# A change to a kernel

A Trainium2 kernel in Tile for eight cores. Each change is traced through the code before it is run; then its result is given, and at the end why.

## The inputs

From the reference program:

~~~python
D_MODEL = 1024
BATCH = 1
SEQ = 512
DEPTH = 1
DEC_BATCH = 1
DEC_SEQ = 256
PAST_LEN = 128
D_FF = 2816
D_SSM = D_MODEL // 2
SSM_GROUP = 16
N_SSM_GROUPS = D_SSM // SSM_GROUP
SSM_STATE = 64
N_HEADS = 8
QK_NOPE = 64
QK_ROPE = 32
V_HEAD = 64
D_ATTN = N_HEADS * V_HEAD
Q_RANK = (3 * D_MODEL) // 8
KV_RANK = D_MODEL // 4
D_IN = D_SSM + Q_RANK + KV_RANK + QK_ROPE
D_MIX = D_SSM + D_ATTN
Q_BLOCK = 128
ROPE_THETA = 10000.0
EPS = 1e-6
DT_MIN = 1e-3
DT_MAX = 1e-1
kernel_name = 'hybrid_s5_mla_macaron_encoder'
F32 = jnp.float32
_first_inputs = setup_float32
_narrow_inputs = setup_float32
~~~

The reference program's inputs, by name, type and shape, before any split over the cores:

~~~text
x_prompt: bfloat16 [1, 512, 1024]
x_sample: bfloat16 [1, 256, 1024]
g_ffn1_pre: bfloat16 [1, 1024]
w_ffn1_gate: bfloat16 [1, 1024, 2816]
w_ffn1_up: bfloat16 [1, 1024, 2816]
w_ffn1_down: bfloat16 [1, 2816, 1024]
g_ffn1_post: bfloat16 [1, 1024]
g_mix_pre: bfloat16 [1, 1024]
w_in: bfloat16 [1, 1024, 1184]
lam_re_fwd: bfloat16 [1, 32, 64]
lam_im_fwd: bfloat16 [1, 32, 64]
log_dt_fwd: bfloat16 [1, 32]
b_re_fwd: bfloat16 [1, 32, 64, 16]
b_im_fwd: bfloat16 [1, 32, 64, 16]
c_re_fwd: bfloat16 [1, 32, 16, 64]
c_im_fwd: bfloat16 [1, 32, 16, 64]
lam_re_bwd: bfloat16 [1, 32, 64]
lam_im_bwd: bfloat16 [1, 32, 64]
log_dt_bwd: bfloat16 [1, 32]
b_re_bwd: bfloat16 [1, 32, 64, 16]
b_im_bwd: bfloat16 [1, 32, 64, 16]
c_re_bwd: bfloat16 [1, 32, 16, 64]
c_im_bwd: bfloat16 [1, 32, 16, 64]
d_skip: bfloat16 [1, 512]
w_glu: bfloat16 [1, 512, 512]
b_glu: bfloat16 [1, 512]
g_ssm_out: bfloat16 [1, 512]
g_q: bfloat16 [1, 384]
w_uq: bfloat16 [1, 384, 768]
g_kv: bfloat16 [1, 256]
w_ukv: bfloat16 [1, 256, 1024]
g_att_out: bfloat16 [1, 512]
w_out: bfloat16 [1, 1024, 1024]
g_mix_post: bfloat16 [1, 1024]
g_ffn2_pre: bfloat16 [1, 1024]
w_ffn2_gate: bfloat16 [1, 1024, 2816]
w_ffn2_up: bfloat16 [1, 1024, 2816]
w_ffn2_down: bfloat16 [1, 2816, 1024]
g_ffn2_post: bfloat16 [1, 1024]
~~~

## The kernel

This version passes the check below. Parts that the changes do not touch are left out, as marked.

~~~python
import math
import numpy as np
import concourse.bass as bass
from concourse import mybir
from concourse.alu_op_type import AluOpType as OP
BF = mybir.dt.bfloat16
HF = mybir.dt.float16
F32 = mybir.dt.float32
I32 = mybir.dt.int32
AF = mybir.ActivationFunctionType
AX = mybir.AxisListType
GRP = [list(range(8))]
EPS = 1e-6
YS = 1.0 / 16
W8 = ("core_a", "core_b", "hbm")
def input_shard_spec():
    s = {}
    for n in ("1", "2"):
        s[f"w_ffn{n}_gate"] = (None, None, W8)
        s[f"w_ffn{n}_up"] = (None, None, W8)
        s[f"w_ffn{n}_down"] = (None, W8, None)
    for d in ("fwd", "bwd"):
# ... lines 23 to 50 left out
def rev(ap):
    *head, (st, n) = ap.ap
    return bass.AP(ap.tensor, ap.offset + st * (n - 1), [*head, (-st, n)])
def kernel(tc, ins, outs):
    nc = tc.nc
    V, S, T, G, SP = nc.vector, nc.scalar, nc.tensor, nc.gpsimd, nc.sync
# ... lines 57 to 63 left out
    mt[:16, 3] = np.tile(np.eye(16), (1, 8))
# ... lines 65 to 83 left out
    ):
        def sb(name, shape, dt=BF, tag=None):
            return pool.tile(list(shape), dt, name=name, tag=tag or name)
        def ring(tag, shape, dt, bufs):
            return pool.tile(list(shape), dt, name=tag, tag=tag, bufs=bufs)
        def ps(tag, shape=(128, 512), dt=F32):
            return psp.tile(list(shape), dt, name=tag, tag=tag, bufs={"mm": 4, "tp": 2, "acc": 2}[tag])
        def x_rows(t):
            return ins["x_prompt"][0, 128 * t:128 * t + 128, :] if t < 4 else ins["x_sample"][0, 128 * (t - 4):128 * (t - 3), :]
        xall = sb("xall", (128, 6, 1024))
        ident, perm, identh = sb("ident", (128, 128)), sb("perm", (128, 128), HF), sb("identh", (128, 128), HF)
# ... lines 95 to 97 left out
        def gu_tiles(n):
            return sb(f"wg{n}", (128, 8, 352), tag="wg"), sb(f"wu{n}", (128, 8, 352), tag="wu"), sb(f"wd{n}", (128, 3, 1024), tag="wd")
        def gu_loads(n):
            out = []
            for w, s_ in zip(wgu[n], (f"w_ffn{n}_gate", f"w_ffn{n}_up")):
                v = ins[s_][0].rearrange("(k p) f -> p k f", p=128)
                out += [dict(out=w[:, k:k + 4], in_=v[:, k:k + 4]) for k in (0, 4)]
            return out
        def load_dn(n):
            wd, d = wgu[n][2], ins[f"w_ffn{n}_down"][0]
            SP.dma_start(out=wd[:, 0:2], in_=d[0:256, :].rearrange("(m p) n -> p m n", p=128))
            SP.dma_start(out=wd[0:96, 2], in_=d[256:352, :])
        warm = sb("warm", (128, 1), F32)
        G.memset(warm[:], 0.0)
        def table(func):
            S.activation(out=warm[0:1], in_=warm[0:1], func=func)
        table(AF.Silu)
        for t in (0, 1):
            SP.dma_start(out=xall[:, t], in_=x_rows(t))
        G.dma_start(out=gains1[:], in_=ins["g_ffn1_pre"][0].rearrange("(k p) -> k p", p=128))
        SP.dma_start(out=perm[:], in_=perm_d[:, :])
        wgu["1"] = gu_tiles("1")
        early = gu_loads("1")
        for n in range(3):
            SP.dma_start(**early[n])
        SP.dma_start(out=xall[:, 2], in_=x_rows(2))
        SP.dma_start(**early[3])
        SP.dma_start(out=xall[:, 3], in_=x_rows(3))
        SP.dma_start(out=ident[:], in_=ident_d[:, :])
        pid = SP.partition_id()
        prm = sb("prm", (16, 128))
        ldt = sb("ldt", (128, 8))
        b1, cl = sb("b1", (128, 8, 16)), sb("cl", (64, 2, 128))
        mats = sb("mats", (128, 4, 128))
        dT = sb("dT", (16, 4))
        ktn = sb("ktn", (128, 532), F32)
        kt = ktn[:, 0:144].rearrange("p (a b) -> p a b", a=8)
        ncst = ktn[:, 144:532].rearrange("p (a b c) -> p a b c", a=2, b=2)
        for i, nme in enumerate(("lam_re_fwd", "lam_re_bwd", "lam_im_fwd", "lam_im_bwd")):
            SP.dma_start(out=prm[4 * i:4 * i + 4, 0:64], in_=ins[nme][0])
        for di, d in enumerate(("fwd", "bwd")):
            SP.dma_start(out=ldt[:, 4 * di:4 * di + 4], in_=ins[f"log_dt_{d}"][0:1, :].broadcast_to([128, 4]))
        SP.dma_start(out=ktn[:], in_=kt_d[0:1, :].broadcast_to([128, 532]))
        load_dn("1")
        for t in (4, 5):
            SP.dma_start(out=xall[:, t], in_=x_rows(t))
        SP.dma_start(out=mats[:], in_=mats_d[:, :].rearrange("p (a b) -> p a b", a=4))
        for di, d in enumerate(("fwd", "bwd")):
            for h, ri in enumerate(("re", "im")):
                SP.dma_start(out=b1[64 * h:64 * h + 64, 4 * di:4 * di + 4], in_=ins[f"b_{ri}_{d}"][0].rearrange("g p c -> p g c"))
                SP.dma_start(out=cl[:, di, 64 * h:64 * h + 64], in_=ins[f"c_{ri}_{d}"][0].rearrange("g c p -> (g c) p"))
        SP.dma_start(out=sel[:], in_=sel_d[:, :])
        SP.dma_start(out=identh[:], in_=identh_d[:, :])
        GI = {"g_ffn1_pre": 0}
        row = 0
        for nme, cnt in (("g_mix_pre", 8), ("g_ffn2_pre", 8), ("g_ssm_out", 4), ("g_att_out", 4), ("g_q", 3), ("g_kv", 2), ("g_ffn1_post", 8)):
            SP.dma_start(out=gains[row:row + cnt, :], in_=ins[nme][0].rearrange("(k p) -> k p", p=128))
            GI[nme] = row + 8
            row += cnt
        SP.dma_start(out=dT[:], in_=ins["d_skip"][0].rearrange("(g c) -> c g", c=16))
        w_in = sb("w_in", (128, 8, 1184))
        v = ins["w_in"][0].rearrange("(k p) f -> p k f", p=128)
        for k in range(0, 8, 2):
            SP.dma_start(out=w_in[:, k:k + 2], in_=v[:, k:k + 2])
        gb = {}
        for nme in ("g_ffn1_post", "g_mix_post", "g_ffn2_post"):
            gb[nme] = sb(nme, (96, 1024))
            SP.dma_start(out=gb[nme][:], in_=ins[nme][0:1, :].broadcast_to([96, 1024]))
        xown = sb("xown", (96, 1024))
        for t in range(6):
            SP.dma_start(out=xown[16 * t:16 * t + 16, :], in_=x_rows(t).rearrange("(b s j) d -> s b j d", b=2, s=8)[bass.ds(pid, 1)])
        rope = sb("rope", (96, 64), F32)
        SP.dma_start(out=rope[:], in_=rope_d[bass.ds(pid * 96, 96), :])
        w_out = sb("w_out", (128, 8, 1024))
        w_uq, w_ukv = sb("w_uq", (128, 3, 768)), sb("w_ukv", (128, 2, 1024))
        w_glu, bglu = sb("w_glu", (128, 4, 512)), sb("bglu", (1, 512))
        SP.dma_start(out=w_uq[:], in_=ins["w_uq"][0].rearrange("(k p) f -> p k f", p=128))
        SP.dma_start(out=w_ukv[:], in_=ins["w_ukv"][0].rearrange("(k p) f -> p k f", p=128))
        SP.dma_start(out=w_glu[:], in_=ins["w_glu"][0].rearrange("(k p) f -> p k f", p=128))
        SP.dma_start(out=bglu[:], in_=ins["b_glu"][0:1, :])
        def const(name, val, w=1):
            c = sb(name, (128, w), F32)
            G.memset(c[:], val)
            return c
        nhalf = const("nhalf", -0.5)
        ones = sb("ones", (128, 128))
        G.memset(ones[:], 1.0)
        wz = sb("wz", (128, 512))
        V.memset(wz[:], 0.0)
        def warm_pe(n, tag="tp"):
            pp = ps(tag)
            for _ in range(n):
                T.matmul(pp[:], lhsT=wz[:, 0:128], rhs=wz[:], start=True, stop=True)
        warm_pe(11, "mm")
        ec, hpi = const("ec", math.e), const("hpi", math.pi / 2)
        FG = sb("FG", (128, 8, 15, 16), tag="PT")
        G.memset(FG[:, 0:4, 8:15], 0.0)
        G.memset(FG[:, 4:8, 0:7], 0.0)
        gT = sb("gT", (128, 53))
        gY = sb("gY", (128, 8), F32)
        def gcol(nme, n, width, lo=0):
            r = GI[nme] + lo
            return gT[:, r:r + n].unsqueeze(2).broadcast_to([128, n, width])
        def rstd(name, ss, n, P, lo=0, scale=1.0, eps=EPS):
            r = sb(name, (128, 1), F32)
            sl = slice(lo, lo + P)
            G.tensor_scalar(out=r[sl], in0=ss, scalar1=scale / n, scalar2=eps, op0=OP.mult, op1=OP.add)
            G.tensor_tensor(out=r[sl], in0=r[sl], in1=nhalf[sl, 0:1], op=OP.pow)
            return r[sl]
        def sumsq(name, ap, P, lo=0, **kw):
            ss = sb(name, (128, 1), F32)
            sl = slice(lo, lo + P)
            j = ring("junk", (128, 1024), BF, 1)
            S.activation(out=j[sl, 0:ap.shape[-1]], in_=ap, func=AF.Square, accum_out=ss[sl], **kw)
            return ss[sl]
        class Ffn:
            def __init__(self, n, rhs, swap, rsd):
                self.n, self.rhs, self.swap, self.rsd = n, rhs, swap, rsd
                self.D = HF if n == "1" else BF
                self.A = {}
            def gu(self, p, m, mid=None):
                wg, wu, _ = wgu[self.n]
                if m == 0:
                    self.A[p] = ring("A", (128, 3, 256), self.D, 2)
                A = self.A[p]
                ms = 128 if m < 2 else 96
                pg = ps("mm")
                for h, w in enumerate((wg, wu)):
                    if h and mid:
                        mid()
                    for k in range(8):
                        T.matmul(pg[:ms, 256 * h:256 * h + 256], lhsT=w[:, k, 128 * m:128 * m + ms], rhs=self.rhs(p, k), start=k == 0, stop=k == 7)
                sg = ring("sg", (128, 256), F32, 2)
                S.activation(out=sg[:ms], in_=pg[:ms, 0:256], func=AF.Silu)
                if self.swap:
                    V.tensor_tensor(
                        out=A[:ms, m].rearrange("p (t r i) -> p r t i", t=2, r=8),
                        in0=pg[:ms, 256:512].rearrange("p (r t i) -> p r t i", t=2, r=8),
                        in1=sg[:ms].rearrange("p (r t i) -> p r t i", t=2, r=8), op=OP.mult)
                else:
                    V.scalar_tensor_tensor(out=A[:ms, m], in0=pg[:ms, 256:512], scalar=YS, in1=sg[:ms], op0=OP.mult, op1=OP.mult)
            def gu_first(self, hT):
                wg, wu, _ = wgu[self.n]
                A = self.A[0] = ring("A", (128, 3, 256), self.D, 2)
                MS = (128, 128, 96)
                self.pgs = [ps("mm") for _ in MS]
                for t in range(2):
                    for m, ms in enumerate(MS):
# ... lines 246 to 255 left out
            def fin_first(self):
                for m, ms in enumerate((128, 128, 96)):
                    V.scalar_tensor_tensor(out=self.A[0][:ms, m], in0=self.pgs[m][:ms, 256:512], scalar=YS, in1=self.sgs[m][:ms], op0=OP.mult, op1=OP.mult)
            def dn(self, p, last=False, mid=None):
                wd, A = wgu[self.n][2], self.A[p]
                part = sb(f"part{self.n}{p}", (128, 2, 1024), self.D, tag=f"part{p % 2}")
                def mms(pd, t, h, msl):
                    for m in msl:
                        ms = 128 if m < 2 else 96
                        T.matmul(pd[:], lhsT=A[:ms, m, 128 * t:128 * t + 128], rhs=wd[:ms, m, 512 * h:512 * h + 512], start=m == 0, stop=m == 2)
                def evac(pd, t, h):
                    if h == 0:
                        V.tensor_copy(out=part[:, t, 0:512], in_=pd[:])
                    else:
                        S.copy(out=part[:, t, 512:1024], in_=pd[:])
                if last:
                    pds = {}
                    for t, h in ((0, 0), (0, 1), (1, 0)):
                        pds[t, h] = ps("mm")
                        mms(pds[t, h], t, h, (0, 1))
                    if mid:
                        mid()
                    for t in range(2):
                        for h in range(2):
                            if (t, h) in pds:
                                mms(pds[t, h], t, h, (2,))
                            else:
                                pds[t, h] = ps("mm")
                                mms(pds[t, h], t, h, range(3))
                            evac(pds[t, h], t, h)
                        send(self.rsd[:, p, t], part[:, t], "R (S i) n -> S (R i) n", {"S": 8})
                    return
                for t in range(2):
                    for h in range(2):
                        pd = ps("mm")
                        mms(pd, t, h, range(3))
                        evac(pd, t, h)
                send(self.rsd[:, p], part[:], "R (S i) t n -> S (R i) t n", {"S": 8})
            def total(self, accs, p, first, last, tts=(0, 1)):
                for h in range(2):
                    for tt in tts:
                        t = 2 * p + tt
                        T.matmul(accs[h][0:96], lhsT=sel[:, 80 - 16 * t:176 - 16 * t], rhs=self.rsd[:, p, tt, 512 * h:512 * h + 512],
                                 start=first and tt == tts[0], stop=last and tt == tts[-1])
        HI = float(np.float32(6.28125))
        LO = float(2 * math.pi - 6.28125)
        PI = 3.1415925
        Z8 = {}
        def ssm_ops():
# ... lines 305 to 310 left out
            yield
            pp = ps("mm")
            T.matmul(pp[:, 0:16], lhsT=prm[:], rhs=ident[0:16, 0:16], start=True, stop=True)
            V.tensor_copy(out=lri[:], in_=pp[:, 0:16])
# ... lines 315 to 359 left out
            yield
            pp = ps("mm")
            T.matmul(pp[:, 0:128], lhsT=mats[:, 0], rhs=b1[:].rearrange("p g c -> p (g c)"), start=True, stop=True)
            T.matmul(pp[:, 128:256], lhsT=mats[:, 1], rhs=craw[:], start=True, stop=True)
# ... lines 364 to 375 left out
            def outer(eng, out, gs, cr, ci, mr, mi, op, tag):
                t1 = ring("ot1" + tag, (128, 4, 8, 16), F32, 1)
                t2 = ring("ot2" + tag, (128, 4, 8, 16), F32, 1)
                sh = [128, 4, 8, 16]
                eng.tensor_tensor(out=t1[:], in0=cr.unsqueeze(3).broadcast_to(sh), in1=mr.unsqueeze(2).broadcast_to(sh), op=OP.mult)
                eng.tensor_tensor(out=t2[:], in0=ci.unsqueeze(3).broadcast_to(sh), in1=mi.unsqueeze(2).broadcast_to(sh), op=OP.mult)
                eng.tensor_tensor(out=out, in0=t1[:], in1=t2[:], op=op)
            CB, CJ = sb("CB", (128, 8, 8, 16)), sb("CJ", (128, 8, 8, 16))
            gsl = [slice(0, 4), slice(4, 8)]
            def cb(gs):
                outer(G, CB[:, gs], gs, lr[:, gs, 8:16], li[:, gs, 8:16], c12[:, 0, gs], c12[:, 1, gs], OP.add, "g")
            def cj(gs):
                outer(G, CJ[:, gs], gs, lr[:, gs, 8:16], li[:, gs, 8:16], c12[:, 1, gs], c12[:, 0, gs], OP.subtract, "g")
            cb(gsl[0])
            s8 = [sb(f"s8_{i}", (128, 8), F32) for i in range(6)]
            def tt(o, x, y_, op):
                V.tensor_tensor(out=s8[o][:], in0=x, in1=y_, op=op)
# ... lines 393 to 418 left out
            for di, gs in enumerate(gsl):
                ks = slice(0, 8) if di == 0 else slice(7, 15)
                outer(V, FG[:, gs, ks], gs, kkr[:, gs], kki[:, gs], b1[:, gs], b3[:, gs], OP.add, "v")
                (cb if di == 0 else cj)(gsl[1])
                yield
            BT, JT = sb("BT", (128, 8, 128)), sb("JT", (128, 8, 128))
# ... lines 425 to 428 left out
            V.tensor_copy(out=BT[:], in_=pt[:])
            S.copy(out=JT[:, :, 0:64], in_=pt[:, :, 64:128])
            S.mul(out=JT[:, :, 64:128], in_=pt[:, :, 0:64], mul=-1.0)
            cj(gsl[0])
# ... lines 433 to 450 left out
            for g in range(4):
                for j in range(8):
                    for di in range(2):
                        T.matmul(pT[:, g, j], lhsT=FG[:, 4 * di + g, 7 - j:15 - j].rearrange("p k c -> p (k c)"), rhs=c12[:, 0, 4 * di + g], start=di == 0, stop=False)
                    T.matmul(pT[:, g, j], lhsT=ident[:], rhs=dm[:, g, 16 * j:16 * j + 16], start=False, stop=True)
            S.copy(out=Tm[:], in_=pT[:].rearrange("p g j c -> p g (j c)"))
            Z8["Tm"] = Tm
        filler = ssm_ops()
        def fill(n=1):
            for _ in range(n):
                next(filler, None)
        xn, rx, hTs = {}, {}, [sb(f"hT{p}", (128, 8, 2, 128), HF) for p in range(3)]
        def stats(t):
            rx[t] = rstd(f"rx{t}", sumsq(f"sx{t}", xall[:, t], 128), 1024, 128)
        def pow_add(t, a_, b_):
            rx[t] = sb(f"rx{t}", (128, 1), F32)
            if b_ is not None:
                G.tensor_tensor(out=a_, in0=a_, in1=b_, op=OP.add)
            G.tensor_tensor(out=rx[t][:], in0=a_, in1=nhalf[:], op=OP.pow)
            rx[t] = rx[t][:]
        def dsum(t, hs):
            j2, ss1 = sb("junk2", (128, 1024), BF, tag="part0"), sb(f"dx{t}", (128, 1), F32)
            V.tensor_tensor_reduce(out=j2[:, hs], in0=xall[:, t, hs], in1=xall[:, t, hs], scale=1.0 / 1024, scalar=EPS, op0=OP.mult, op1=OP.add, accum_out=ss1[:])
            return ss1[:]
        def scale(t):
            xn[t] = sb(f"xn{t}", (128, 1024), HF, tag=f"xn{t % 2}")
            V.tensor_scalar(out=xn[t][:], in0=xall[:, t], scalar1=rx[t], scalar2=None, op0=OP.mult)
        def trans(t, tag=None):
            h = hTs[t // 2][:, :, t % 2]
            n = 5 if tag else 8
            pt = ps(tag or "tp", (128, n, 128), HF)
            pt2 = ps(tag, (128, 3, 128), HF) if tag else None
            for k in range(8):
                T.transpose(pt[:, k] if k < n else pt2[:, k - n], xn[t][:, 128 * k:128 * k + 128], perm[:])
            V.tensor_tensor(out=h[:, 0:n], in0=pt[:], in1=gcol("g_ffn1_pre", n, 128), op=OP.mult)
            for k in range(n, 8):
                S.activation(out=h[:, k], in_=pt2[:, k - n], func=AF.Copy, scale=gT32[:, k:k + 1])
        for t in range(2):
            s_ = sumsq(f"sx{t}", xall[:, t, 512:1024], 128, scale=1 / 32)
            pow_add(t, dsum(t, slice(0, 512)), s_)
        pt = ps("mm", (128, 64))
        T.matmul(pt[:, 0:8], lhsT=gains1[:], rhs=perm[0:8, 0:8], start=True, stop=True)
        gT32 = sb("gT32", (128, 8), F32)
        V.tensor_copy(out=gT[:, 0:8], in_=pt[:, 0:8])
        scale(0)
        scale(1)
        V.tensor_copy(out=gT32[:], in_=gT[:, 0:8])
        warm_pe(2, "mm")
        trans(0, "tp")
        trans(1, "acc")
        warm_pe(2, "mm")
        f1 = Ffn("1", lambda p, k: hTs[p][:, k].rearrange("p t i -> p (t i)"), False, None)
        f1.gu_first(hTs[0])
        fill()
        pow_add(2, dsum(2, slice(0, 1024)), None)
        stats(3)
        scale(2)
        scale(3)
        f1.fin_first()
        trans(2, "tp")
        trans(3, "acc")
        accs = [ps("acc") for _ in range(2)]
        stats(4)
        stats(5)
        scale(4)
        scale(5)
        rsd1 = sb("rsd1", (128, 3, 2, 1024), HF, tag="xall")
        U, Z = sb("U", (96, 8, 64)), sb("Z", (128, 6, 258), HF)
        ys_, ya = sb("yssm", (96, 8, 64)), sb("yatt", (96, 8, 64))
        coll = tc.collective(replica_groups=GRP, shared_outs=[rsd1[:], U[:], Z[:, :, 0:256], ys_[:], ya[:]], sems=8)
        cc = coll.__enter__()
        sems = list(cc.sems)
        def send(dst, src_, pattern, sizes=None, mode="rearrange", acquire=None):
            sem = sems.pop(0)
            inc = cc.remote_dma_broadcast_einops(dst, src_, remote_sem=sem, sizes=sizes, **{mode: pattern})
            cc.wait_inc(sem, inc, acquire=[dst if acquire is None else acquire])
        f1.rsd = rsd1
        f1.gu(1, 0)
        trans(4)
        trans(5)
        fill(2)
        f1.dn(0)
        fill(2)
        f1.gu(1, 1)
        fill()
        f1.gu(1, 2)
        fill()
        f1.gu(2, 0)
        fill(2)
        f1.dn(1)
        fill()
        f1.gu(2, 1)
        hx = sb("hx", (128, 8, 96), HF, tag="hT0")
        pt = ps("tp", (128, 8, 96), BF)
        for k in range(8):
            T.transpose(pt[:, k], xown[:, 128 * k:128 * k + 128], ident[0:96, 0:96])
        V.tensor_tensor(out=hx[:], in0=pt[:], in1=gcol("g_mix_pre", 8, 96), op=OP.mult)
        cx = sumsq("cx", xown[:], 96, scale=1 / 32)
        G.tensor_scalar(out=cx, in0=cx, scalar1=1.0, scalar2=EPS, op0=OP.mult, op1=OP.add)
        f1.gu(2, 2)
        def early_totals():
            f1.total(accs, 0, True, False)
            f1.total(accs, 1, False, False)
        f1.dn(2, True, early_totals)
        zqk = sb("zqk", (96, 672), F32, tag="part1")
        zu = sb("zu", (96, 2, 512), F32, tag="hT1")
        def z_part(h, lo, w):
            pz = ps("mm")
            for k in range(8):
                T.matmul(pz[0:96, 0:w], lhsT=h[:, k], rhs=w_in[:, k, lo:lo + w], start=k == 0, stop=k == 7)
            return pz
        fill(2)
        S.copy(out=zu[:, 0], in_=z_part(hx, 0, 512)[0:96])
        f1.total(accs, 2, False, True)
        def rstd2(name, halves, g, yg, sl, scale, eps, split):
            ss = []
            for h, y in enumerate(halves):
                if h and split:
                    ss.append(sb(f"{name}1", (128, 1), F32)[sl])
                    j = sb("jf", (96, 512), BF, tag="part1")
                    V.tensor_tensor_reduce(out=j[sl], in0=y, in1=y, scale=scale * scale, scalar=0.0, op0=OP.mult, op1=OP.add, accum_out=ss[1])
                else:
                    ss.append(sumsq(f"{name}{h}", y, sl.stop - sl.start, sl.start, scale=scale))
            for h, y in enumerate(halves):
                V.tensor_tensor(out=yg[sl, 512 * h:512 * h + 512], in0=y, in1=g[sl, 512 * h:512 * h + 512], op=OP.mult)
            r = sb("r" + name, (128, 1), F32)[sl]
            G.tensor_scalar(out=r, in0=ss[0], scalar1=ss[1], scalar2=eps, op0=OP.add, op1=OP.add)
            G.tensor_tensor(out=r, in0=r, in1=nhalf[sl, 0:1], op=OP.pow)
            return r
        def transpose96(src_, n, gname, D=BF, step=4):
            pt = ps("tp", (128, n, 96), D)
            o = sb("T" + (gname or "y"), (128, n, 96), D)
            for lo in range(0, n, step):
                hi = min(n, lo + step)
                for k in range(lo, hi):
                    T.transpose(pt[:, k], src_[:, 128 * k:128 * k + 128], (ident if D == BF else identh)[0:96, 0:96])
                if gname:
                    V.tensor_tensor(out=o[:, lo:hi], in0=pt[:, lo:hi], in1=gcol(gname, hi - lo, 96, lo), op=OP.mult)
                else:
                    V.tensor_copy(out=o[:, lo:hi], in_=pt[:, lo:hi])
            return o
        def dot(name, a_, b_, init):
            o = sb(name, (128, 1), F32)
            j = sb("jd", (96, 1024), BF, tag="part0")
            V.tensor_tensor_reduce(out=j[:, 0:a_.shape[-1]], in0=a_, in1=b_, scale=2.0 / 1024, scalar=init, op0=OP.mult, op1=OP.add, accum_out=o[0:96])
            return o[0:96]
        def rs_of(name, m, v_, eps):
            o = sb(name, (128, 1), F32)[0:96]
            if m is not None:
                G.tensor_scalar(out=o, in0=v_, scalar1=eps, scalar2=m, op0=OP.mult, op1=OP.add)
            G.tensor_tensor(out=o, in0=v_ if m is None else o, in1=nhalf[0:96, 0:1], op=OP.pow)
            return o
        ysb = sb("ysb", (96, 1024), HF, tag="xn1")
        S.copy(out=ysb[:, 0:512], in_=accs[0][0:96])
        V.tensor_copy(out=ysb[:, 512:1024], in_=accs[1][0:96])
        gate = sb("gate", (1, 2), F32)
        SP.dma_start(out=gate[:, 0:1], in_=rsd1[0:1, 2, 1, 0:2].bitcast(F32))
        wgu["2"] = gu_tiles("2")
        for d in gu_loads("2"):
            SP.dma_start(**d)
        load_dn("2")
        pkx = ps("mm")
        def zxk(ks):
            for k in ks:
                T.matmul(pkx[0:96, 0:288], lhsT=hx[:, k], rhs=w_in[:, k, 896:1184], start=k == 0, stop=k == 7)
        zxk(range(2))
        hy = sb("hy", (128, 8, 96), HF, tag="hT2")
        pts = [ps("tp", (128, 4, 96), HF) for _ in range(2)]
        for h in range(2):
            for k in range(4):
                T.transpose(pts[h][:, k], ysb[:, 512 * h + 128 * k:512 * h + 128 * k + 128], identh[0:96, 0:96])
            V.tensor_tensor(out=hy[:, 4 * h:4 * h + 4], in0=pts[h][:], in1=gY[:, 4 * h:4 * h + 4].unsqueeze(2).broadcast_to([128, 4, 96]), op=OP.mult)
            zxk((range(2, 4), range(4, 8))[h])
        r = sb("ra", (128, 1), F32)[0:96]
        sy = sumsq("sa", ysb[:], 96, scale=1 / 16)
        G.tensor_scalar(out=r, in0=sy, scalar1=1.0, scalar2=4 * EPS * YS * YS, op0=OP.mult, op1=OP.add)
        G.tensor_tensor(out=r, in0=r, in1=nhalf[0:96, 0:1], op=OP.pow)
        fill(2)
        yg = sb("yga", (96, 1024), HF, tag="xn0")
        V.tensor_tensor(out=yg[:], in0=ysb[:], in1=gb["g_ffn1_post"][:], op=OP.mult)
        sqy = sumsq("sqy", yg[:], 96, scale=1 / 32)
        pu = z_part(hy, 0, 512)
        S.copy(out=zqk[:, 384:672], in_=pkx[0:96, 0:288])
        S.copy(out=zqk[:, 0:384], in_=z_part(hx, 512, 384)[0:96, 0:384])
        pq = z_part(hy, 512, 384)
        pk = z_part(hy, 896, 288)
        xy = dot("xy", yg[:], xown[:], 0.0)
        vx = sb("vx", (128, 1), F32)[0:96]
        V.tensor_scalar(out=vx, in0=sqy, scalar1=r, scalar2=xy, op0=OP.mult, op1=OP.add)
        V.tensor_scalar(out=vx, in0=vx, scalar1=r, scalar2=cx, op0=OP.mult, op1=OP.add)
        rz = rs_of("rz", None, vx, 0)
        V.scalar_tensor_tensor(out=zu[:, 1], in0=pu[0:96], scalar=r, in1=zu[:, 0], op0=OP.mult, op1=OP.add)
        u = sb("u", (96, 8, 64))
        S.activation(out=u[:].rearrange("p a b -> p (a b)"), in_=zu[:, 1], func=AF.Copy, scale=rz)
        send(U[:], u[:], "R (c j) S f -> S (R c) j f", {"j": 8})
        G.memset(Z[:, :, 256:258], 1.0)
        fill()
        qr, kvr = sb("qr", (96, 384), HF), sb("kvr", (96, 256), HF)
        V.scalar_tensor_tensor(out=qr[:], in0=pq[0:96, 0:384], scalar=r, in1=zqk[:, 0:384], op0=OP.mult, op1=OP.add)
        mq = sumsq("mq", qr[:], 96, scale=0.5)
        Ug = sb("Ug", (96, 4, 8, 16))
        V.tensor_copy(out=Ug[:], in_=U[:].rearrange("p j (g c) -> p g j c", g=4))
        V.scalar_tensor_tensor(out=kvr[:], in0=pk[0:96, 0:256], scalar=r, in1=zqk[:, 384:640], op0=OP.mult, op1=OP.add)
        rq = rs_of("rq", mq, vx, 96 * EPS)
        mk = sumsq("mk", kvr[:], 96, scale=1 / 16)
        rk = rs_of("rk", mk, vx, EPS)
        pe = sb("pe", (96, 9, 32), F32)
        V.scalar_tensor_tensor(out=pe[:, 8], in0=pk[0:96, 256:288], scalar=r, in1=zqk[:, 640:672], op0=OP.mult, op1=OP.add)
        CB, CJ, sinP, cosP, D0, BT, JT = (Z8[k] for k in ("CB", "CJ", "sinP", "cosP", "D0", "BT", "JT"))
        Pc, Psn = sb("Pc", (128, 8, 96)), sb("Psn", (128, 8, 96))
        R0 = sb("R0", (128, 8, 97), F32, tag="pha")
        R1 = sb("R1", (128, 8, 96), F32, tag="q776")
        G.memset(R0[:, :, 0:1], 0.0)
        def nat(ap, back):
            e = ap.ap[-1][0]
            if back:
                return bass.AP(ap.tensor, ap.offset + 95 * e, [ap.ap[0], (-e, 12), (-12 * e, 8)])
            return ap.rearrange("p (r t) -> p t r", r=8)
        sa = sb("sa", (96, 8, 256), HF, tag="part0")
        Us = sb("Us", (128, 4, 96))
        pt = ps("tp", (128, 4, 96), BF)
        for g in range(4):
            T.transpose(pt[:, g], Ug[:, g].rearrange("p j c -> p (j c)"), ident[0:96, 0:96])
        V.tensor_copy(out=Us[:], in_=pt[:])
        SP.dma_start(out=gate[:, 1:2].bitcast(BF)[:, 0:1], in_=Us[0:1, 0, 0:1])
        v = ins["w_out"][0].rearrange("(k p) f -> p k f", p=128)
        for k in range(0, 8, 2):
            SP.dma_start(out=w_out[:, k:k + 2], in_=v[:, k:k + 2])
        def bj(di):
            out = []
            for mat, tr in ((BT, cosP), (JT, sinP)):
                pw = ps("mm", (128, 4, 96))
                for g in range(4):
                    T.matmul(pw[:, g], lhsT=mat[:, 4 * di + g], rhs=nat(Us[:, g], di), start=True, stop=True)
                out.append(pw)
            return out
        def rop(di, pw, pj):
            gs = slice(4 * di, 4 * di + 4)
            V.tensor_tensor(out=R0[:, gs, 1:97], in0=pw[:], in1=cosP[:, gs, 1:97], op=OP.mult)
            V.tensor_tensor(out=R1[:, gs], in0=pj[:], in1=sinP[:, gs, 1:97], op=OP.mult)
            V.tensor_tensor(out=R0[:, gs, 1:97], in0=R0[:, gs, 1:97], in1=R1[:, gs], op=OP.add)
        qT_ = transpose96(qr, 3, "g_q", HF)
        w0 = bj(0)
        kT_ = transpose96(kvr, 2, "g_kv", HF)
        rop(0, *w0)
        puq = []
        for h in range(2):
            pp = ps("mm")
            for k in range(3):
                T.matmul(pp[0:96, 0:384], lhsT=qT_[:, k], rhs=w_uq[:, k, 384 * h:384 * h + 384], start=k == 0, stop=k == 2)
            puq.append(pp[0:96, 0:384].rearrange("p (h f) -> p h f", h=4))
        for h in range(2):
            hs = slice(4 * h, 4 * h + 4)
            V.tensor_scalar(out=pe[:, hs], in0=puq[h][:, :, 64:96], scalar1=rq, scalar2=None, op0=OP.mult)
            S.activation(out=sa[:, hs, 32:96], in_=puq[h][:, :, 0:64], func=AF.Copy, scale=rq)
        V.tensor_scalar(out=pe[:, 8], in0=pe[:, 8], scalar1=rz, scalar2=None, op0=OP.mult)
        t1, t2 = sb("rt1", (96, 9, 32), F32), sb("rt2", (96, 9, 2, 16), F32)
        G.tensor_tensor(out=t1[:], in0=pe[:], in1=rope[:, 0:32].unsqueeze(1).broadcast_to([96, 9, 32]), op=OP.mult)
        pe2 = pe[:].rearrange("p h (s f) -> p h s f", s=2)
        for s_ in range(2):
            G.tensor_tensor(out=t2[:, :, s_], in0=pe2[:, :, 1 - s_], in1=rope[:, 32 + 16 * s_:48 + 16 * s_].unsqueeze(1).broadcast_to([96, 9, 16]), op=OP.mult)
        t2f = t2[:].rearrange("p h s f -> p h (s f)")
        G.tensor_tensor(out=sa[:, :, 0:32], in0=t1[:, 0:8], in1=t2f[:, 0:8], op=OP.add)
        G.tensor_tensor(out=sa[:, :, 96:128], in0=t1[:, 8:9].broadcast_to([96, 8, 32]), in1=t2f[:, 8:9].broadcast_to([96, 8, 32]), op=OP.add)
        w1 = bj(1)
        rop(1, *w1)
        for h in range(2):
            pp = ps("mm")
            for k in range(2):
                T.matmul(pp[0:96], lhsT=kT_[:, k], rhs=w_ukv[:, k, 512 * h:512 * h + 512], start=k == 0, stop=k == 1)
            S.activation(out=sa[:, 4 * h:4 * h + 4, 128:256], in_=pp[0:96].rearrange("p (h f) -> p h f", h=4), func=AF.Copy, scale=rk)
        send(Z[:, :, 0:256], sa[:], "R (t i) S f -> S (R i) t f", {"i": 16})
        table(AF.Gelu_apprx_tanh)
        fill(20)
        warm_pe(4)
        Tm = Z8["Tm"]
        x1 = sb("x1", (96, 1024), HF)
        Rb = sb("Rb", (128, 8, 97))
        for gs in (slice(0, 4), slice(4, 8)):
            V.tensor_tensor_scan(out=Rb[:, gs].rearrange("p a b -> p (a b)"), data0=D0[:, gs].rearrange("p a b -> p (a b)"),
                                 data1=R0[:, gs].rearrange("p a b -> p (a b)"), initial=0.0, op0=OP.mult, op1=OP.add)
            if gs.start == 0:
                V.memset(Rb[:, 0:4, 64:65], 0.0)
        V.memset(Rb[:, 4:8, 32:33], 0.0)
        ptq, ptk = ps("tp", (128, 768), HF), ps("tp", (128, 768), HF)
        for t in range(6):
            T.transpose(ptk[0:96, 128 * t:128 * t + 128], Z[:, t, 96:192], identh[:])
        for t in range(6):
            T.transpose(ptq[0:96, 128 * t:128 * t + 128], Z[:, t, 0:96], identh[:])
        qT, kT = sb("qT", (96, 768), HF, tag="ot1v"), sb("kT", (96, 768), HF, tag="ot2v")
        S.copy(out=kT[:], in_=ptk[0:96])
        S.copy(out=qT[:], in_=ptq[0:96])
        for eng, o, q in ((V, Pc, cosP), (G, Psn, sinP)):
            for di in range(2):
                gs = slice(4 * di, 4 * di + 4)
                if di == 0:
                    ov = o[:, gs].rearrange("p d (r t) -> p d t r", r=8)
                else:
                    b = o[:, gs]
                    ov = bass.AP(b.tensor, b.offset + 95, [*b.ap[:2], (-1, 12), (-12, 8)])
                (eng if di == 0 else V).tensor_tensor(out=ov, in0=Rb[:, gs, 0:96].rearrange("p d (t r) -> p d t r", r=8),
                                  in1=q[:, gs, 0:96].rearrange("p d (t r) -> p d t r", r=8), op=OP.mult)
        nmx = sb("nmx", (128, 6), F32)
        Pq, PTT, PTl = sb("Pq", (128, 5, 512), HF, tag="PT"), sb("PTT", (128, 4, 4, 128), HF, tag="hT0"), sb("PTl", (128, 2, 2, 128), HF, tag="ot1g")
        py = ps("acc")
        po_ = ps("acc")
        po = po_[:, 0:390].rearrange("p (t f) -> p t f", t=6)
        for g in range(4):
            o = py[0:96, 128 * g:128 * g + 128]
            T.matmul(o, lhsT=Us[:, g], rhs=Tm[:, g], start=True, stop=False)
            for n_, (P_, C_) in enumerate(((Pc, CB), (Psn, CJ))):
                T.matmul(o, lhsT=P_[:, g], rhs=C_[:, g].rearrange("p k c -> p (k c)"), start=False, stop=False)
                T.matmul(o, lhsT=P_[:, 4 + g], rhs=C_[:, 4 + g].rearrange("p k c -> p (k c)"), start=False, stop=n_ == 1)
        V.scalar_tensor_tensor(out=x1[:], in0=yg[:], scalar=r, in1=xown[:], op0=OP.mult, op1=OP.add)
        sc = []
        for t in range(4):
            sc.append(ps("mm"))
            T.matmul(sc[t][:], lhsT=qT[:, 128 * t:128 * t + 128], rhs=kT[:, 0:512], start=True, stop=True)
            V.tensor_reduce(out=nmx[:, t:t + 1], in_=sc[t][:], axis=AX.X, op=OP.max, negate=True)
        Yb = sb("Yb", (96, 8, 64))
        S.activation(out=Yb[:].rearrange("p j (g c) -> p g j c", g=4), in_=py[0:96].rearrange("p (g j c) -> p g j c", g=4, j=8), func=AF.Gelu_apprx_tanh)
        send(ys_[:], Yb[:], "R (S c) j f -> S (c j) R f", {"S": 8})
        sc.append(ps("acc"))
        for j in range(2):
            T.matmul(sc[4][:, 256 * j:256 * j + 256], lhsT=qT[:, 512 + 128 * j:640 + 128 * j], rhs=kT[:, 512:768], start=True, stop=True)
        warm_pe(3)
        table(AF.Exp)
        rec = sb("rec", (128, 6, 1), F32)
        Ob = sb("Ob", (128, 6, 64))
        def pv_(t, o):
            n, k0 = (4, 0) if t < 4 else (2, 4)
            for k in range(n):
                T.matmul(po[:, t], lhsT=o[:, k], rhs=Z[:, k0 + k, 192:257], start=k == 0, stop=k == n - 1)
        def norm(ts):
            V.reciprocal(out=rec[:, ts], in_=po[:, ts, 64:65])
            V.tensor_tensor(out=Ob[:, ts], in0=po[:, ts, 0:64], in1=rec[:, ts].broadcast_to([128, ts.stop - ts.start, 64]), op=OP.mult)
# ... lines 787 to 789 left out
        def glu(t):
            if t == 0:
                yT[0] = transpose96(ysf, 4, None)
                return
            pg[0] = ps("mm")
            T.matmul(pg[0][0:96], lhsT=ones[0:1, 0:96], rhs=bglu[:], start=True, stop=False)
            for k in range(4):
                T.matmul(pg[0][0:96], lhsT=yT[0][:, k], rhs=w_glu[:, k], start=False, stop=k == 3)
        os_ = {}
        tnh, vv = sb("tnh", (96, 512)), sb("vv", (96, 512))
        def soft_a(t):
            src_, dst = (sc[t][:], Pq[:, t]) if t < 4 else (sc[4][:, 256 * (t - 4):256 * (t - 3)], Pq[:, 4, 256 * (t - 4):256 * (t - 3)])
            S.activation(out=dst, in_=src_, func=AF.Exp, bias=nmx[:, t:t + 1])
        def soft_t(t):
            dst = Pq[:, t] if t < 4 else Pq[:, 4, 256 * (t - 4):256 * (t - 3)]
            n = 4 if t < 4 else 2
            pt = ps("tp", (128, n, 128), HF)
            for k in range(n):
                T.transpose(pt[:, k], dst[:, 128 * k:128 * k + 128], identh[:])
            os_[t] = PTT[:, t] if t < 4 else PTl[:, t - 4]
            V.tensor_copy(out=os_[t], in_=pt[:])
# ... lines 811 to 823 left out
        S.activation(out=tnh[:], in_=pg[0][0:96], func=AF.Tanh, scale=0.5)
# ... lines 825 to 833 left out
        ms_ = sb("ms", (96, 1024), tag="xn1")
        mm = sb("mm", (96, 1024), tag="part1")
        for h in range(2):
            hs = slice(512 * h, 512 * h + 512)
            pp = ps("mm")
            for k in range(4):
                T.matmul(pp[0:96], lhsT=vT[:, k], rhs=w_out[:, k, hs], start=k == 0, stop=k == 3)
            if h == 0:
                aT = transpose96(yaf, 4, "g_att_out")
# ... lines 843 to 848 left out
        for h in range(2):
            hs = slice(512 * h, 512 * h + 512)
            pp = ps("mm")
            for k in range(4):
                T.matmul(pp[0:96], lhsT=aT[:, k], rhs=w_out[:, 4 + k, hs], start=k == 0, stop=k == 3)
            V.scalar_tensor_tensor(out=mm[:, hs], in0=pp[0:96], scalar=ra, in1=ms_[:, hs], op0=OP.mult, op1=OP.add)
            sm.append(sumsq(f"sm{h}", mm[:, hs], 96, scale=1 / 32))
            V.tensor_tensor(out=ygm[:, hs], in0=mm[:, hs], in1=gb["g_mix_post"][:, hs], op=OP.mult)
            s2y.append(sumsq(f"s2y{h}", ygm[:, hs], 96, scale=1 / 32))
        xy2 = dot("xy2", ygm[:], x1[:], 0.0)
# ... lines 859 to 864 left out
        G.tensor_tensor(out=rm, in0=rm, in1=nhalf[0:96, 0:1], op=OP.pow)
        rsd2 = sb("rsd2", (128, 3, 2, 1024), tag="w_in")
        fin = sb("fin", (128, 6, 1024), tag="xall")
        hall = [sb(f"hall{p}", (128, 8, 8, 32), tag=f"hT{p}") for p in range(3)]
# ... lines 869 to 877 left out
        S.activation(out=d2[:], in_=ident[0:96, 0:96], func=AF.Copy, scale=r2)
        px = [ps("acc") for _ in range(2)]
        for k in range(8):
            o = px[k // 4][:, 96 * (k % 4):96 * (k % 4) + 96]
            ks = slice(128 * k, 128 * k + 128)
            T.matmul(o, lhsT=ygm[:, ks], rhs=d1[:], start=True, stop=False)
            T.matmul(o, lhsT=x1[:, ks], rhs=d2[:], start=False, stop=True)
        warm_pe(8)
        for p in range(3):
# ... lines 887 to 895 left out
        TAGS = {0: ("xn0", "xn1"), 1: ("w_glu", "xown"), 2: ("xn0", "xn1"), 3: ("w_glu", "x1")}
        def final_a(n, accs, lo, hi, split=False):
            sl = slice(lo, hi)
            yg = sb(f"ygf{n}", (96, 1024), BF, tag=TAGS[n][0])
            r = rstd2(f"f{n}", [a[sl] for a in accs], gb["g_ffn2_post"], yg, sl, 1 / 16, 4 * EPS, split)
            def apply():
                xf = sb(f"xf{n}", (96, 1024), BF, tag=TAGS[n][1])
                for h in range(2):
                    hs = slice(512 * h, 512 * h + 512)
                    if h == 0:
                        V.tensor_scalar(out=yg[sl, hs], in0=yg[sl, hs], scalar1=r, scalar2=None, op0=OP.mult)
                    else:
                        S.activation(out=yg[sl, hs], in_=yg[sl, hs], func=AF.Copy, scale=r)
                for h in range(2):
                    hs = slice(512 * h, 512 * h + 512)
                    V.tensor_tensor(out=xf[sl, hs], in0=yg[sl, hs], in1=x2[sl, hs], op=OP.add)
                return xf
            return apply
        def final_b(xf, ts):
            sem, inc = sems.pop(0), 0
            for t in ts:
                inc += cc.remote_dma_broadcast_einops(fin[:, t], xf[16 * t:16 * t + 16], remote_sem=sem, repeat="R (b j) n -> S (b R j) n", sizes={"b": 2})
            cc.wait_inc(sem, inc, acquire=[fin[:, ts[0]:ts[-1] + 1]])
            for t in ts:
                o = outs[0][0, 128 * t:128 * t + 128, :] if t < 4 else outs[1][0, 128 * (t - 4):128 * (t - 3), :]
                (S if t == 5 else SP).dma_start(out=o, in_=fin[:, t])
        for m in range(3):
            f2.gu(0, m)
        f2.gu(1, 0)
        f2.dn(0)
        f2.gu(1, 1)
        f2.gu(1, 2)
        f2.gu(2, 0)
        f2.dn(1)
        accs = [ps("acc") for _ in range(2)]
        f2.total(accs, 0, True, True)
        xf = final_a(0, accs, 0, 32)()
        f2.gu(2, 1)
        final_b(xf, (0, 1))
        accs = [ps("acc") for _ in range(2)]
        fin1 = []
        def mid():
            f2.total(accs, 1, True, True)
            fin1.append(final_a(1, accs, 32, 64))
        f2.gu(2, 2, mid)
        xf = fin1[0]()
        final_b(xf, (2, 3))
        f2.dn(2, True)
        accs = [ps("acc") for _ in range(2)]
        f2.total(accs, 2, True, True)
        xf = final_a(2, accs, 64, 96)()
        final_b(xf, (4,))
        final_b(xf, (5,))
        coll.__exit__(None, None, None)
~~~

## The check

Each version is built for the chip and then run in the instruction-level simulator with its race detector on. The run must end, and the outputs must be finite and agree with the reference within bounds. A version can fail by a data race, a semaphore race, a deadlock, NaN or inf, wrong values, a read of memory that it has not written, or a refusal by the build. The simulator fills memory that was never written with NaN and refuses most reads of bytes that still belong to an earlier tile. Tile gives a tile its slot at its first write; tiles of one tag take their slots in the order in which the code first writes them, while other ready work may be reordered; a deadlock over slots is found when the kernel is built.

## Change 1, to the kernel above

~~~diff
--- before.py
+++ after.py
@@ -173,8 +173,6 @@
         w_glu, bglu = sb("w_glu", (128, 4, 512)), sb("bglu", (1, 512))
         SP.dma_start(out=w_uq[:], in_=ins["w_uq"][0].rearrange("(k p) f -> p k f", p=128))
         SP.dma_start(out=w_ukv[:], in_=ins["w_ukv"][0].rearrange("(k p) f -> p k f", p=128))
-        SP.dma_start(out=w_glu[:], in_=ins["w_glu"][0].rearrange("(k p) f -> p k f", p=128))
-        SP.dma_start(out=bglu[:], in_=ins["b_glu"][0:1, :])
         def const(name, val, w=1):
             c = sb(name, (128, w), F32)
             G.memset(c[:], val)
@@ -510,10 +508,7 @@
         trans(2, "tp")
         trans(3, "acc")
         accs = [ps("acc") for _ in range(2)]
-        stats(4)
-        stats(5)
-        scale(4)
-        scale(5)
+        fill()
         rsd1 = sb("rsd1", (128, 3, 2, 1024), HF, tag="xall")
         U, Z = sb("U", (96, 8, 64)), sb("Z", (128, 6, 258), HF)
         ys_, ya = sb("yssm", (96, 8, 64)), sb("yatt", (96, 8, 64))
@@ -526,20 +521,25 @@
             cc.wait_inc(sem, inc, acquire=[dst if acquire is None else acquire])
         f1.rsd = rsd1
         f1.gu(1, 0)
+        stats(4)
+        fill()
+        f1.gu(1, 1)
+        stats(5)
+        scale(4)
+        fill()
+        f1.dn(0)
         trans(4)
-        trans(5)
-        fill(2)
-        f1.dn(0)
-        fill(2)
-        f1.gu(1, 1)
+        scale(5)
         fill()
         f1.gu(1, 2)
+        trans(5)
         fill()
         f1.gu(2, 0)
+        fill()
+        f1.dn(1)
         fill(2)
-        f1.dn(1)
+        f1.gu(2, 1)
         fill()
-        f1.gu(2, 1)
         hx = sb("hx", (128, 8, 96), HF, tag="hT0")
         pt = ps("tp", (128, 8, 96), BF)
         for k in range(8):
@@ -550,7 +550,6 @@
         f1.gu(2, 2)
         def early_totals():
             f1.total(accs, 0, True, False)
-            f1.total(accs, 1, False, False)
         f1.dn(2, True, early_totals)
         zqk = sb("zqk", (96, 672), F32, tag="part1")
         zu = sb("zu", (96, 2, 512), F32, tag="hT1")
@@ -560,7 +559,13 @@
                 T.matmul(pz[0:96, 0:w], lhsT=h[:, k], rhs=w_in[:, k, lo:lo + w], start=k == 0, stop=k == 7)
             return pz
         fill(2)
-        S.copy(out=zu[:, 0], in_=z_part(hx, 0, 512)[0:96])
+        pzu = ps("mm")
+        def zxu(ks):
+            for k in ks:
+                T.matmul(pzu[0:96], lhsT=hx[:, k], rhs=w_in[:, k, 0:512], start=k == 0, stop=k == 7)
+        zxu(range(3))
+        f1.total(accs, 1, False, False)
+        zxu(range(3, 5))
         f1.total(accs, 2, False, True)
         def rstd2(name, halves, g, yg, sl, scale, eps, split):
             ss = []
@@ -609,20 +614,16 @@
         for d in gu_loads("2"):
             SP.dma_start(**d)
         load_dn("2")
-        pkx = ps("mm")
-        def zxk(ks):
-            for k in ks:
-                T.matmul(pkx[0:96, 0:288], lhsT=hx[:, k], rhs=w_in[:, k, 896:1184], start=k == 0, stop=k == 7)
-        zxk(range(2))
         hy = sb("hy", (128, 8, 96), HF, tag="hT2")
         pts = [ps("tp", (128, 4, 96), HF) for _ in range(2)]
         for h in range(2):
             for k in range(4):
                 T.transpose(pts[h][:, k], ysb[:, 512 * h + 128 * k:512 * h + 128 * k + 128], identh[0:96, 0:96])
             V.tensor_tensor(out=hy[:, 4 * h:4 * h + 4], in0=pts[h][:], in1=gY[:, 4 * h:4 * h + 4].unsqueeze(2).broadcast_to([128, 4, 96]), op=OP.mult)
-            zxk((range(2, 4), range(4, 8))[h])
+            zxu((range(5, 6), range(6, 8))[h])
         r = sb("ra", (128, 1), F32)[0:96]
         sy = sumsq("sa", ysb[:], 96, scale=1 / 16)
+        S.copy(out=zu[:, 0], in_=pzu[0:96])
         G.tensor_scalar(out=r, in0=sy, scalar1=1.0, scalar2=4 * EPS * YS * YS, op0=OP.mult, op1=OP.add)
         G.tensor_tensor(out=r, in0=r, in1=nhalf[0:96, 0:1], op=OP.pow)
         fill(2)
@@ -630,7 +631,7 @@
         V.tensor_tensor(out=yg[:], in0=ysb[:], in1=gb["g_ffn1_post"][:], op=OP.mult)
         sqy = sumsq("sqy", yg[:], 96, scale=1 / 32)
         pu = z_part(hy, 0, 512)
-        S.copy(out=zqk[:, 384:672], in_=pkx[0:96, 0:288])
+        S.copy(out=zqk[:, 384:672], in_=z_part(hx, 896, 288)[0:96, 0:288])
         S.copy(out=zqk[:, 0:384], in_=z_part(hx, 512, 384)[0:96, 0:384])
         pq = z_part(hy, 512, 384)
         pk = z_part(hy, 896, 288)
@@ -673,8 +674,10 @@
             T.transpose(pt[:, g], Ug[:, g].rearrange("p j c -> p (j c)"), ident[0:96, 0:96])
         V.tensor_copy(out=Us[:], in_=pt[:])
         SP.dma_start(out=gate[:, 1:2].bitcast(BF)[:, 0:1], in_=Us[0:1, 0, 0:1])
+        SP.dma_start(out=w_glu[:], in_=ins["w_glu"][0].rearrange("(k p) f -> p k f", p=128))
+        SP.dma_start(out=bglu[:], in_=ins["b_glu"][0:1, :])
         v = ins["w_out"][0].rearrange("(k p) f -> p k f", p=128)
-        for k in range(0, 8, 2):
+        for k in range(0, 4, 2):
             SP.dma_start(out=w_out[:, k:k + 2], in_=v[:, k:k + 2])
         def bj(di):
             out = []
@@ -720,6 +723,9 @@
                 T.matmul(pp[0:96], lhsT=kT_[:, k], rhs=w_ukv[:, k, 512 * h:512 * h + 512], start=k == 0, stop=k == 1)
             S.activation(out=sa[:, 4 * h:4 * h + 4, 128:256], in_=pp[0:96].rearrange("p (h f) -> p h f", h=4), func=AF.Copy, scale=rk)
         send(Z[:, :, 0:256], sa[:], "R (t i) S f -> S (R i) t f", {"i": 16})
+        SP.dma_start(out=gate[:, 0:1], in_=Z[0:1, 0, 0:2].bitcast(F32))
+        for k in range(4, 8, 2):
+            SP.dma_start(out=w_out[:, k:k + 2], in_=v[:, k:k + 2])
         table(AF.Gelu_apprx_tanh)
         fill(20)
         warm_pe(4)
~~~

### Trace

1. Hunks in order.
 - (a) The `w_glu` and `bglu` loads leave the opening SP list.
 - (b) `stats(4)`, `stats(5)`, `scale(4)`, `scale(5)` leave their place before `rsd1`; one `fill()` replaces them. This touches xall, rx4, rx5, junk, xn0, xn1.
 - (c) The schedule after `coll.__enter__` is rewoven: stats, scale, `trans(4)`, `trans(5)`, `dn(0)`, `dn(1)`, fills.
 - (d) `early_totals` loses `f1.total(accs, 1, ...)`.
 - (e) `pzu` ("mm") is an accumulation spread over `zxu` calls, with totals 1 and 2 between them.
 - (f) `pkx`/`zxk` go; `zxu` takes their place in the hy loop; `zu[:, 0]` is copied after `sy`.
 - (g) `zqk[:, 384:672]` comes from `z_part(hx, 896, 288)`.
 - (h) `w_glu`, `bglu` load after the Us gate; `w_out` k = 0, 2 stay there.
 - (i) A new gate DMA from Z follows its send, then `w_out` k = 4, 6.

2. Filler count, because `Z8[k]` is read while the code is traced. Before, up to that read: 1 + (2+2+1+1+2+1) + 2 + 2 + 1 = 15. After: 1 + 1 (new) + 1+1+1+1+1+2+1 + 2 + 2 + 1 = 15. The same generator steps are done by `CB, CJ, ... = (Z8[k] ...)`. Some filler bodies are left out; their order among themselves does not change.

3. Does the new order feed each FFN stage? Row block 4: `stats(4)`, `scale(4)`, `trans(4)`; block 5: `stats(5)`, `scale(5)`, `trans(5)`. Both transposes precede `f1.gu(2, 0)`, the first reader of `hTs[2]`. xn4 takes tag xn0 after xn2, last read by `trans(2)`; xn5 takes xn1 after `trans(3)`. `gu(1, 1)` and `gu(1, 2)` read `hTs[1]`, already complete. Ring "A" has 2 slots: A[2] is first written in `gu(2, 0)`, after `dn(0)` has read A[0]. `dn(1)` follows `gu(1, 2)`. All inputs are present.

4. xall and rsd1 share tag "xall". `rsd1` is named and handed to `shared_outs` before the code reads xall in `stats(4)`, `stats(5)`, `scale(4)` and `scale(5)`; `dn(0)`'s send to `rsd1[:, 0]` even precedes `scale(5)`. Can rsd1 overwrite rows 4 and 5 too early? Locally, a tile's release depends on all of its accessors, the late ones included, so rsd1 gets its slot only once `scale(5)` is accounted for.

5. Can that wait form a cycle? `scale(5)` needs rx5, xall[:, 5] and the xn1 slot. rx5 comes from `sumsq` (junk, one slot, previous user `stats(4)`) and two G operations. The xn1 slot needs only `trans(3)`. None of these needs rsd1, a send or a collective wait. The filler, `gu(1, 1)` and `dn(0)`'s matmuls also run without rsd1. `dn(2)` reuses part0 after send 0, but lies behind everything. The send is held back while other ready work passes it. No cycle follows from the printed lines.

6. What about a peer's write into this core's slot? The local release alone does not stop a remote engine. The collective receives `rsd1[:]` in `shared_outs`, and its peers wait for ready signals. A ready signal for rsd1 has to follow the slot's grant, hence the release of step 4, hence `scale(5)` on this core. The inside of that handshake is not printed, so this closes on the acquired tile, with some doubt left. The likely cost is a later first send.

7. Sends and semaphores: `dn(0)`, `dn(1)`, two from `dn(2)`, U, Z and those after keep their order and count, so `sems.pop(0)` gives the same assignment against `sems=8`. Each `total` follows its send's `wait_inc` with an acquire of the part it reads.

8. Totals: `accs` starts with `first=True` in total 0 (inside `dn(2)`), then total 1, then total 2 with stop. Each h owns one "acc" bank. Between them `zxu(range(3))` and `zxu(range(3, 5))` write the `pzu` bank of "mm". The start flag clears written-bits only in its own 2 KiB bank, as the Trainium skill's PSUM page states, and two live tiles do not share a bank. The open groups do not disturb one another.

9. `pzu` trips: k = 0,1,2; then 3,4; then 5 at h = 0; then 6,7 at h = 1. Start is at k = 0 and stop at k = 7, each index once, with 512 fp32 columns filling one bank. `fill(2)` precedes its allocation, and no "mm" tile is taken before `S.copy(out=zu[:, 0], in_=pzu[0:96])`. zu's reader, the `scalar_tensor_tensor` with `pu`, comes later. zu takes hT1 after `gu(1, 2)`. hx stays live through both `z_part(hx, ...)` calls, before PTT takes hT0.

10. "mm" slots after `fill(2)`: pu, the 896 part, the 512 part and pq occupy four; pk needs one back. The two hx parts are freed by ScalarE copies that do not need pk. Even if pk had to wait for pu, pu's reader needs r and zu, not pk. No cycle. `z_part(hx, 896, 288)[0:96, 0:288]` matches `zqk[:, 384:672]`, 288 wide.

11. Late weights: who writes w_glu and bglu before `glu`? The moved DMAs, traced before `glu` is called; the later tiles with tag "w_glu" come after. All four w_out pairs are written: k = 0, 2 after the Us gate, k = 4, 6 after Z. Is `v` still w_out's view there? Between the two loops no printed line assigns `v`; `gu_loads` has its own local one. The aT matmul reads `w_out[:, 4 + k]` later.

12. New gate DMA: `Z[0:1, 0, 0:2]` is two fp16 values, 4 bytes at offset 0, bitcast to one F32, into `gate[:, 0:1]`, a (1, 1) to (1, 1) copy. Those bytes are received under the send's `acquire=[Z[:, :, 0:256]]`. The earlier rsd1 gate write to the same word is a tracked write after write. Could SP, held for Z, block what Z needs? Of what the Z send needs, `w_ukv` and `rope` come from DMAs issued earlier, and what follows on SP is w_out, needed only after attention. Nothing waits backwards.

13. Space: no large tile is added; pzu replaces pkx.

14. Weighing: schedule, accumulation and load moves close on printed lines. The riskiest access is `scale(5)` reading `xall[:, 5]` after rsd1 has entered the collective; the release that depends on all accessors closes it locally, and the ready signal tied to `shared_outs` closes it across cores. The forecast is a pass, the remaining doubt lying in that handshake as a race or a slot deadlock.

Verdict before the run: it passes the check (chance of passing: 70 in 100).

### Result

The version deadlocked.

~~~text
concourse.bass_interp.DeadlockException: Deadlock detected!
Tile rsd1_427 (needed by I-433, InstRemoteDMABroadcastHostgenTriggerAnt from kernel.py::516) is waiting for a slot of tag 'xall' of pool 'sb' (bufs=1); all of that tag's slots are held by xall_102.
If the tiles on a line above must be live at the same time, raise bufs= for their tag or give some of them another tag.
Core 0, ins I-434, InstRegisterAlu from kernel.py::516 deadlocked waiting for instruction I-433, InstRemoteDMABroadcastHostgenTriggerAnt from kernel.py::516 to start in instruction I-434
Core 0, ins I-460, InstTensorScalarPtr from kernel.py::202 deadlocked waiting for instruction I-434, InstRegisterAlu from kernel.py::516 to start in instruction I-460
Core 0, ins I-461, InstTensorTensor from kernel.py::203 deadlocked waiting for instruction I-460, InstTensorScalarPtr from kernel.py::202 to complete in instruction I-461
Core 0, ins I-465, InstMemset from kernel.py::319 deadlocked waiting for instruction I-461, InstTensorTensor from kernel.py::203 to start in instruction I-465
Core 0, ins I-466, InstTensorTensor from kernel.py::320 deadlocked waiting for instruction I-465, InstMemset from kernel.py::319 to start in instruction I-466
Core 0, ins I-476, InstTensorTensor from kernel.py::332 deadlocked waiting for instruction I-466, InstTensorTensor from kernel.py::320 to start in instruction I-476
Core 0, ins I-477, InstTensorTensor from kernel.py::332 deadlocked waiting for instruction I-476, InstTensorTensor from kernel.py::332 to start in instruction I-477
Core 0, ins I-502, InstTensorScalarPtr from kernel.py::202 deadlocked waiting for instruction I-477, InstTensorTensor from kernel.py::332 to start in instruction I-502
Core 0, ins I-503, InstTensorTensor from kernel.py::203 deadlocked waiting for instruction I-502, InstTensorScalarPtr from kernel.py::202 to complete in instruction I-503
Core 0, ins I-505, InstTensorScalarPtr from kernels/tile_own_
~~~

## Trying a fix

The message says that rsd1 waits for the single "xall" slot, held by xall_102. Counting from the hunk headers, line 516 is `cc = coll.__enter__()`, not `dn(0)`'s send, so I-433 is a trigger issued on entry. I-434 waits for it, and I-460 and I-461, `rstd`'s two G operations (lines 202 and 203), stand behind I-434. Lines 319 and 332 are left out, likely filler. I-502 and I-503 repeat 202 and 203, so they fit `stats(4)` then `stats(5)`; the message is cut there. `scale(4)` and `scale(5)` need rx4 and rx5 and are xall's last readers, which closes the cycle. Hunk (b) set it off. Every xall reader must be traced before entry. Hoisting only the stats would leave the scales behind V filler that may need G.

~~~diff
--- before.py
+++ after.py
@@ -509,4 +509,8 @@
         trans(3, "acc")
         accs = [ps("acc") for _ in range(2)]
+        stats(4)
+        stats(5)
+        scale(4)
+        scale(5)
         fill()
         rsd1 = sb("rsd1", (128, 3, 2, 1024), HF, tag="xall")
@@ -522,13 +526,9 @@
         f1.rsd = rsd1
         f1.gu(1, 0)
-        stats(4)
         fill()
         f1.gu(1, 1)
-        stats(5)
-        scale(4)
         fill()
         f1.dn(0)
         trans(4)
-        scale(5)
         fill()
         f1.gu(1, 2)
~~~

All xall readers now precede rsd1 and the entry, as in the passing version, so nothing that releases the slot stands behind I-433. xn4 and xn5 need only `trans(2)` and `trans(3)`, traced earlier. The filler count stays 15, and the new weave of `dn`, `trans` and fills, the pzu split and the late loads remain. The main risk is a second fault that the deadlock hid, in the pzu accumulation or in the Z gate; both close on the printed lines. Chance of passing: 86 in 100.

The patched version passed the check.

The run confirms that the four calls placed before `rsd1` remove the deadlock, and that the pzu split and the late loads pass; the patched version was not run on a chip. The patch cures the fault but gives up the spread of stats and scales among the `gu` calls. "Every xall reader must be traced before entry" is too strong: a reader that waits on nothing behind the trigger could follow. Lines 319 and 332 are left out but lie inside `ssm_ops()`, so they are filler; that V filler may need G was a guess at left-out lines, and hoisting the stats alone was not run.

## Why change 1 failed

A slot is granted only after the old tile's last reader, so where the order on Pool is fixed, as it is here, no such reader may depend on Pool work queued behind the instruction that waits for the slot. That the entry issues such an instruction, and that the Pool instructions behind it wait for it to start, comes from the message. Before the change, all four calls stood ahead of `rsd1 = sb(...)` and `coll.__enter__()`.

On a chip. The build stops while the instructions are being ordered, so no program exists and nothing reaches a chip.

The trace in hindsight. Step 5 went wrong: "None of these needs rsd1, a send or a collective wait." It listed "two G operations" for rx5 without asking what precedes them on the Pool queue, and assumed that "The send is held back while other ready work passes it." Its claim that the filler runs without rsd1 was false too: the message shows I-465 to I-477, from lines inside `ssm_ops()`, waiting behind I-461. So its close, "No cycle follows from the printed lines", did not rest on a full check, since the filler's lines are partly left out.

Step 4 was right that `rsd1` gets its slot only once `scale(5)` is accounted for, but it did not ask whether the entry itself needs the slot. Step 5 held back only the send in `dn(0)`. Step 6 wrote that a ready signal "has to follow the slot's grant", yet saw only "a later first send" as the likely cost. Joining that sentence to the two G operations in `rstd` would have raised the question. The printed order of `coll.__enter__()`, `stats(4)` and `stats(5)`, with `tag="xall"` on `rsd1`, pointed to it before the run; that a trigger of the entry stands ahead of those Pool instructions is not printed in the kernel and comes from the message.

Step 14's forecast of a pass falls with step 5, although its remaining doubt did name a slot deadlock. The recount of 15 fills in step 2 holds, and it still holds in the patched version.

To carry over. When work is moved past the entry of a collective whose shared output reuses an older tile's slot, check that every remaining reader of the old tile, and all that feeds those readers, can finish without waiting for any Pool instruction queued behind the entry's trigger.
